# A change to a kernel

A Trainium2 kernel in raw Bass. Each change is traced through the code before it is run; then its result is given, and at the end why.

## The inputs

From the reference program:

~~~python
D_MODEL = 1024
BATCH = 1
SEQ = 512
DEPTH = 2
DEC_BATCH = 8
DEC_SEQ = 16
PAST_LEN = 512
CHUNK = 64
N_AB = (DEPTH + 1) // 2
N_ATT = DEPTH // 2
D_A = D_MODEL // 2
HEAD_A = 64
H_A = D_A // HEAD_A
DECAY_LORA = 64
AAA_LORA = 64
GATE_LORA = 128
A_COLS = 3 * D_A + DECAY_LORA + AAA_LORA + GATE_LORA
LNX_EPS = 64e-5
D_B = D_MODEL - D_A
GROUP_CH = 16
N_GROUPS = D_B // GROUP_CH
P_STATE = 64
AB_COLS = A_COLS + D_B
HEAD_DIM = 64
N_HEADS = D_MODEL // HEAD_DIM
N_KV = 4
GQ = N_HEADS // N_KV
WINDOW = 128
WIN_CHUNKS = WINDOW // CHUNK
WIN_BUF = min(WINDOW, PAST_LEN)
QKV_COLS = (N_HEADS + 2 * N_KV) * HEAD_DIM
SCALE = HEAD_DIM ** -0.5
D_FF = 4 * D_MODEL
RMS_EPS = 1e-6
kernel_name = 'hybrid_rwkv7_s5_swa_stream_step'
~~~

The reference program's inputs, by name, type and shape:

~~~text
x_prompt: float32 [1, 512, 1024]
x_sample: float32 [8, 16, 1024]
state_rwkv: float32 [1, 8, 8, 64, 64]
state_shift: float32 [1, 8, 1792]
state_ssm_re: float32 [1, 8, 32, 64]
state_ssm_im: float32 [1, 8, 32, 64]
cache_k: float32 [1, 8, 128, 4, 64]
cache_v: float32 [1, 8, 128, 4, 64]
norm_mix: float32 [2, 1024]
norm_ffn: float32 [2, 1024]
ab_w_in: float32 [1, 1024, 2304]
ab_mu: float32 [1, 1792]
rwkv_w0: float32 [1, 512]
rwkv_w2: float32 [1, 64, 512]
rwkv_a0: float32 [1, 512]
rwkv_a2: float32 [1, 64, 512]
rwkv_g2: float32 [1, 128, 512]
rwkv_k_k: float32 [1, 512]
rwkv_k_a: float32 [1, 512]
rwkv_r_k: float32 [1, 8, 64]
rwkv_lnx_w: float32 [1, 512]
rwkv_lnx_b: float32 [1, 512]
s5_lam_re: float32 [1, 32, 64]
s5_lam_im: float32 [1, 32, 64]
s5_log_dt: float32 [1, 32]
s5_b_re: float32 [1, 32, 64, 16]
s5_b_im: float32 [1, 32, 64, 16]
s5_c_re: float32 [1, 32, 16, 64]
s5_c_im: float32 [1, 32, 16, 64]
s5_d: float32 [1, 512]
s5_w_glu: float32 [1, 512, 512]
ab_w_out: float32 [1, 1024, 1024]
att_w_qkv: float32 [1, 1024, 1536]
att_q_norm: float32 [1, 64]
att_k_norm: float32 [1, 64]
att_sinks: float32 [1, 16]
att_w_out: float32 [1, 1024, 1024]
ffn_w1: float32 [2, 1024, 4096]
ffn_w2: float32 [2, 4096, 1024]
~~~

## The kernel

This version passes the check below. Parts that the changes do not touch are left out, as marked.

~~~python
from contextlib import ExitStack
import concourse.bass as bass
from concourse import mybir
F32 = mybir.dt.float32
F32R = mybir.dt.float32r
ALU = mybir.AluOpType
ACT = mybir.ActivationFunctionType
AX = mybir.AxisListType
P = 128
D = 1024
KT = D // P
NP_TOK, NB, ST = 512, 8, 16
T = NP_TOK + NB * ST
HALF = T // 2
NPAIR = 4
A_TILES = 14
ZW = 1 + NP_TOK + NB * (1 + ST)
CH = 64
NCH = NP_TOK // CH
# ... lines 20 to 23 left out
SLOT = 2048
FF_TILES = 16
KEYS = 80
# ... lines 27 to 30 left out
N_IN, N_OUT, N_FF, N_QKV = 9, 4, 8, 6
SLOTS = N_IN + N_OUT + 4 * N_FF + N_QKV + N_OUT + 4 * N_FF
# ... lines 33 to 46 stand in the diff
C_ID, C_ONE, C_BD, C_PS, C_SS = 0, 1, 2, 3, 4
C_I64 = 5 * P
# ... lines 49 to 51 left out
CST_COLS = C_RST + T
def hybrid_step(nc, xT, w, prm, cst, shift, w2a2, g2, wglu, bc5, h05, s0, ckT, cv, cko, cvo,
                y, o_shift, o_srw, o_prw, o_s5p, o_s5s, o_kv, o_ck, o_cv):
    with ExitStack() as ctx:
        def sb(name, shape, dt=F32, c=ctx):
            return c.enter_context(nc.sbuf_tensor(name, shape, dt))
        PS = ctx.enter_context(nc.psum_tensor("PS", [P, 8, 512], F32))
        X = sb("X", [P, KT, T])
        WR = sb("WR", [P, 2, SLOT])
        PR = sb("PR", [P, PRM_COLS])
        CS = sb("CS", [P, CST_COLS])
# ... lines 63 to 69 stand in the diff
            TT = sb("TT", [P, 5 * 256], F32, c0)
            W2 = sb("W2", [P, 512], F32, c0)
# ... lines 72 to 75 left out
        WH = sb("WH", [P, 2, SLOT], F32R)
        WL = sb("WL", [P, 2, SLOT], F32R)
        with ExitStack() as c1:
            HH = sb("HH", [P, FF_TILES, T], F32R, c1)
            HL = sb("HL", [P, FF_TILES, T], F32R, c1)
            XH = sb("XH", [P, KT, T], F32R, c1)
            XL = sb("XL", [P, KT, T], F32R, c1)
        XHB, XLB = HH[:, 0:KT], HH[:, KT:2 * KT]
        with ExitStack() as c3:
# ... lines 85 to 131 left out
                return Z[:, 4 + p, 0:T]
            def KAPPA(p):
# ... lines 134 to 171 stand in the diff
            return Z[:, 8 + p, 0:T]
        LS, ARS = O0, [AR2, AR1]
        def prm_col(name, i=0):
            return PR[:, PRM[name][0] + i:PRM[name][0] + i + 1]
# ... lines 176 to 179 left out
        IDN, ONES, BD = cstt(C_ID), cstt(C_ONE), cstt(C_BD)
# ... lines 181 to 190 left out
        def sem(name):
            return ctx.enter_context(nc.semaphore(name))
# ... lines 193 to 195 left out
        w_split = sem("w_split")
        wh_in = [sem("wh_in0"), sem("wh_in1")]
        unit_done = sem("unit_done")
        unit_evac = sem("unit_evac")
# ... lines 200 to 235 left out
                                                                   sem("ab_out"))
        qk_inv, qk_spread = sem("qk_inv"), sem("qk_spread")
# ... lines 238 to 244 stand in the diff
        stored = sem("stored")
        AO = N_IN + N_OUT + 4 * N_FF + N_QKV
# ... lines 247 to 249 left out
            def o(ins):
                n[0] += 1
                ins.then_inc(s, 1)
                eng.wait_ge(s, n[0])
            return o
        stages, at = {}, 0
# ... lines 256 to 260 left out
        def unit0(name):
            return 2 * stages[name][0]
        def end_unit(name):
            return 2 * sum(stages[name])
# ... lines 265 to 268 left out
        BANK = [0, 2, 4]
        LEVELS = [5, 5, 3]
        LV_PAIR = sum(LEVELS)
        TOK_ORDER, TOK_BANK = [4, 0, 1, 2, 3], [4, 5, 4, 5, 4]
# ... lines 273 to 338 left out
        def _(pool):
            def wslot(i):
                return w[i] if isinstance(i, int) else w[bass.ds(i, 1)].rearrange("a p c -> p (a c)")
            def split(r, k, reused):
                if reused:
                    pool.wait_ge(unit_done, 4 * k + (2 * r - 2))
                pool.dma_start(WH[:, r], wslot(2 * k + r)).then_inc(wh_in[r], 16)
                pool.wait_ge(w_in[r], 16 * k + 16)
                pool.wait_ge(wh_in[r], 16 * k + 16)
                nc.gpsimd.tensor_tensor(WL[:, r], WR[:, r], WH[:, r].bitcast(F32), ALU.subtract).then_inc(w_split, 2)
# ... lines 349 to 391 left out
            def rwkv():
# ... lines 393 to 400 left out
                for p in range(NPAIR):
# ... lines 402 to 409 left out
                    masked(2, TOK[:, 4, 2].rearrange("p (h k) -> p h k", h=2))
                    pool.wait_ge(au_ready, 3 * p + 1)
# ... lines 412 to 426 stand in the diff
            with pool.Fori(1, N_IN // 2) as i:
                for r in range(2):
                    split(r, i, True)
            split(0, N_IN // 2, True)
            pool.wait_ge(unit_done, 2 * N_IN)
# ... lines 432 to 436 left out
                s5_samples(j5)
            rwkv()
# ... lines 439 to 453 stand in the diff
                split(0, SLOTS // 2, True)
        @block.tensor
        def _(pe):
            mm, tr = nc.tensor.matmul, nc.tensor.transpose
            def norm(L):
                if L == 0:
                    pe.wait_ge(cst_in, 16)
                pe.wait_ge(sq_added, (KT - 1) * (L + 1))
# ... lines 462 to 469 left out
            def slot_as_ready(name, xh, xl, kt, wait, order, L=None):
                s0 = stages[name][0]
                pe.wait_ge(w_split, 2 * s0 + 2)
                wh = WH[:, s0 % 2].rearrange("p (k c) -> p k c", k=kt)
                wl = WL[:, s0 % 2].rearrange("p (k c) -> p k c", k=kt)
# ... lines 475 to 490 left out
            def slot(name, i, u, xh, xl, kt, bank0=0, between=None):
                s0 = stages[name][0]
                par = (s0 + u) % 2
                pe.wait_ge(w_split, 2 * i + 2 * (s0 + 1))
                wh = WH[:, par].rearrange("p (k c) -> p k c", k=kt)
                wl = WL[:, par].rearrange("p (k c) -> p k c", k=kt)
                for j in range(2):
                    bank = 2 * j if j or not bank0 else bank0
                    if (not isinstance(i, int) or 2 * (s0 + i) + j > 1) and bank < 4:
                        pe.wait_ge(unit_evac, 2 * i + (2 * s0 + j - 1))
                    for h in (range(2) if kt == KT else [j]):
                        out = PS[:, bank + (h if kt == KT else 0), 0:HALF]
                        cols = slice(h * HALF, (h + 1) * HALF)
                        wc = slice(j * P, (j + 1) * P) if kt == KT else slice(0, P)
                        for k in range(kt):
# ... lines 506 to 515 stand in the diff
                if wait:
                    slot_as_ready(name, xh, xl, kt, wait, order or range(kt), L)
                    slot(name, 1, 1, xh, xl, kt)
                with pe.Fori(1 if wait else 0, stages[name][1] // 2) as i:
                    for u in range(2):
                        slot(name, 2 * i + u, u, xh, xl, kt)
            def s5_front(j5):
                pe.wait_ge(m1t_ready, j5 + 1)
                for i in range(4):
                    ri, t2 = i // 2, i % 2
# ... lines 526 to 882 left out
            def rwkv():
# ... lines 884 to 892 left out
                for c in range(1, NCH):
                    chain(NPAIR - 1, c)
# ... lines 895 to 901 stand in the diff
                pe.wait_ge(unit_evac, unit0("qkv") + 4)
                pe.wait_ge(v_pad, 1)
                pe.wait_ge(qk_rms, 2)
                for n in range(lo, hi):
                    if n >= 4:
                        pe.wait_ge(vw_ready, n - 3)
                    for i in range(2):
                        if n < NCH:
                            last = tr(PS[:, 4 + n % 4, i * P:(i + 1) * P], VP[:, i, n * CH:n * CH + P], IDN)
                        else:
                            a = CH + NP_TOK + (n - NCH) * ST
                            last = tr(PS[0:ST, 4 + n % 4, i * P:(i + 1) * P], VP[:, i, a:a + ST], IDN)
                    last.then_inc(vw_tr, 1)
            def query_sums(p):
                pe.wait_ge(qk_sq, 2 * p + 4)
                for m in range(2):
                    for t in range(5):
# ... lines 919 to 945 stand in the diff
                        for g in range(4):
                            half, t2 = g % 2, g // 2
# ... lines 948 to 990 stand in the diff
                            g = 4 * (i % 2) + 2 * half
# ... lines 992 to 1003 stand in the diff
                    values(i - 3)
# ... lines 1005 to 1033 stand in the diff
                    if hf:
                        stage(f"up{l}1", XH, XL, KT)
# ... lines 1036 to 1039 left out
                    stage(f"dn{l}{hf}", HH, HL, FF_TILES, h_wait)
            slot_as_ready("in", XHB, XLB, KT, xn_wait(0), range(KT), 0)
# ... lines 1042 to 1048 left out
                    {1: ln_squares, 3: ln_back, 5: gate}[n](NPAIR - 1)
                xn_wait(1)(n)
# ... lines 1051 to 1060 stand in the diff
            o = sequencer(act, act_seq)
            fn = nc.scalar.activation
            def halves(bank):
                return PS[:, bank:bank + 2, 0:HALF]
            def h2(ap):
                return ap.rearrange("p (h t) -> p h t", h=2)
            def norm(L, n):
                xh = XHB if L == 0 else XH
                for k in range(KT):
                    if L == 0:
                        if k == 0:
                            act.wait_ge(params_in, 16)
                            fn(S5[:, 0], prm_cols("ldt"), ACT.Exp).then_inc(s5_fn, 1)
                        act.wait_ge(x_in[k], 16)
                    else:
                        act.wait_ge(unit_evac, NORM_UNIT[L](k))
                    fn(xh[:, k], X[:, k], ACT.Copy, scale=prm_col("g", 8 * L + k)).then_inc(xn_hi, 1)
# ... lines 1078 to 1084 stand in the diff
            def in_stage():
                s5_scalars()
                act.wait_ge(unit_evac, 6)
# ... lines 1088 to 1098 left out
            def s5_front(j5):
                for i in range(4):
                    ri, t2 = i // 2, i % 2
# ... lines 1102 to 1247 left out
            def ab_high(k):
# ... lines 1249 to 1251 left out
                else:
                    act.wait_ge(glu_out, k - 3)
                    fn(prompt_cols(XHB[:, k]), GO5[k - 4][:, :, 0:NCP], ACT.Copy, scale=0.25)
                    for h in range(2):
                        last = fn(sample_cols(XHB[:, k], h), GO5[k - 4][:, :, NCP + h * NB:NCP + (h + 1) * NB], ACT.Copy,
                                  scale=0.25)
# ... lines 1258 to 1269 left out
            def square(m):
                u0, t = unit0("qkv"), NORM_TILES[m]
                act.wait_ge(unit_evac, u0 + QKV_TILES.index(t) + 1)
                if m >= 2:
                    act.wait_ge(qk_sum, m - 1 if m < 4 else (m + 2) // 2)
                fn(SC[:, m % 2], Q[:, t] if t < 8 else KR[:, t - 8], ACT.Square).then_inc(qk_sq, 1)
            def key_root(m):
                act.wait_ge(qk_sum, m + 1)
                fn(h2(SC[:, 2 + m]), halves(4 + 2 * m), ACT.Sqrt, bias=prm_col("eps"), scale=1.0 / 64).then_inc(qk_rms, 1)
# ... lines 1279 to 1285 stand in the diff
                    act.wait_ge(vw_tr, n + 1)
                    if n < NCH:
                        fn(VW[:, n], PS[:, 4 + n % 4, 0:256], ACT.Copy).then_inc(vw_ready, 1)
# ... lines 1289 to 1359 stand in the diff
            act.dma_start(HB[:, :, 0], h05).then_inc(s5_in, 16)
            norm(0, 0)
            act.dma_start(o_ck, cko).then_inc(stored, 16)
            act.dma_start(o_cv, cvo).then_inc(stored, 16)
# ... lines 1364 to 1380 left out
        def _(dve):
# ... lines 1382 to 1384 left out
            M, A, S_ = ALU.mult, ALU.add, ALU.subtract
# ... lines 1386 to 1860 left out
            def ab_low(k):
# ... lines 1862 to 1864 left out
                else:
                    hi = XHB[:, k].bitcast(F32)
                    stt(prompt_cols(XLB[:, k]), GO5[k - 4][:, :, 0:NCP], 0.25, prompt_cols(hi), M, S_)
                    for h in range(2):
                        last = stt(sample_cols(XLB[:, k], h), GO5[k - 4][:, :, NCP + h * NB:NCP + (h + 1) * NB], 0.25,
                                   sample_cols(hi, h), M, S_)
                    last.then_inc(xn_lo, 1)
            def add_tiles(name, L):
                dve.wait_ge(unit_evac, unit0(name))
                for k in range(KT):
# ... lines 1875 to 1881 stand in the diff
            def add_halves_norm(name, L):
                u0 = unit0(name)
                dve.wait_ge(unit_evac, u0)
                for k in range(KT):
                    for j in range(2):
                        dve.wait_ge(unit_done, u0 + 2 * k + j + 1)
                        xk = X[:, k, j * HALF:(j + 1) * HALF]
                        tt(xk, PS[:, 2 * j, 0:HALF], xk, A).then_inc(unit_evac, 1)
# ... lines 1890 to 1898 left out
            def hidden(name, hidx):
                u0, b = unit0(name), FF_TILES * hidx
                with dve.Fori(0, FF_TILES // 2) as i:
                    for j in range(2):
                        dve.wait_ge(unit_done, 2 * i + (u0 + j + 1))
                        stt(h2(SC[:, j]), halves(2 * j), 0.0, h2(RSTD), ALU.max, M).then_inc(unit_evac, 1)
                        dve.wait_ge(h_hi, 2 * i + (b + j + 1))
                        m = bass.ds(2 * i + j, 1)
                        tt(HL[:, m].rearrange("p a t -> p (a t)"), SC[:, 2 + j],
                           HH[:, m].rearrange("p a t -> p (a t)").bitcast(F32), S_).then_inc(h_lo, 1)
            def key_norm(m):
                dve.wait_ge(qk_rms, m + 1)
                r = SC[:, 2 + m]
                o(v.reciprocal(r, r))
# ... lines 1913 to 1922 stand in the diff
                u0, tile = unit0("qkv"), QKV_TILES[j]
                dve.wait_ge(unit_done, u0 + j + 1)
                dst = Q[:, tile] if tile < 8 else (KR[:, tile - 8] if tile < 10 else VP[:, tile - 10, CH:CH + T])
                tt(h2(dst), halves(2 * (j % 2)), h2(RSTD), M).then_inc(unit_evac, 1)
            def dup_keys():
                dve.wait_ge(qk_ready, 2)
                for kv in range(4):
                    i, src = kv // 2, slice(64 * (kv % 2), 64 * (kv % 2) + 64)
                    for half in range(2):
# ... lines 1932 to 1977 stand in the diff
            def out_low(i):
                dve.wait_ge(o_hi, i + 1)
                ps, dst = o_tiles(i, XLB)
                _, hi = o_tiles(i, XHB)
                tt(dst, ps, hi.bitcast(F32), S_).then_inc(o_lo, 1)
            def qkv_attention():
                dve.wait_ge(unit_done, unit0("qkv"))
                v.memset(VP[:, :, 0:CH], 0.0).then_inc(v_pad, 1)
                qkv_evac(0)
                qkv_evac(1)
                qkv_evac(2)
                key_norm(0)
# ... lines 1990 to 2022 stand in the diff
                norm_low(0, 0, k)
            rstd(0)
# ... lines 2025 to 2035 left out
            add_tiles("ao", 3)
# ... lines 2037 to 2040 left out
SHAPES = [(P, KT, T), (P, A_TILES, 1 + NB), (NPAIR, P, NB, 64), (NPAIR, P, 64), (P, 2, NPR5), (P, 2, NPR5, NB),
# ... lines 2042 to 2058 left out
    return np.concatenate(tiles, axis=1).astype(np.float32)
def cols(a):
    return a.reshape(-1, P).T
def kernel(**inputs):
# ... lines 2063 to 2088 left out
    sinks = x["att_sinks"][0].reshape(4, 2, 2)
    parts = [cols(x["ab_mu"][0])]
    parts += [cols(x[n][0]) for n in ("rwkv_w0", "rwkv_a0", "rwkv_k_k", "rwkv_k_a")]
    parts += [cols(x["rwkv_r_k"][0].reshape(-1)), cols(x["rwkv_lnx_w"][0]), cols(x["rwkv_lnx_b"][0])]
    parts += [cols(x[n][l]) for l in range(2) for n in ("norm_mix", "norm_ffn")]
    parts += [np.tile(x["att_q_norm"][0], 2)[:, None], np.tile(x["att_k_norm"][0], 2)[:, None]]
# ... lines 2095 to 2101 stand in the diff
                    pairs(x["s5_c_im"][0].transpose(0, 2, 1))], axis=1)
    h05 = np.stack([pairs(x[n][0].transpose(1, 2, 0)) for n in ("state_ssm_re", "state_ssm_im")], axis=1)
    s0 = x["state_rwkv"][0].reshape(NB, NPAIR, 2, 64, 64).transpose(1, 2, 4, 0, 3)
    shift = np.zeros((P, A_TILES, 1 + NB), f)
    shift[:, :, 1:] = x["state_shift"][0].reshape(NB, A_TILES, P).transpose(2, 1, 0)
    ck, cv = x["cache_k"][0], x["cache_v"][0]
    ckT = np.tile(ck[:, 64:].transpose(3, 2, 0, 1), (2, 1, 1, 1))
    arrays = dict(
# ... lines 2110 to 2112 left out
        s0=s0.reshape(NPAIR, P, NB, 64), ckT=ckT, cv=cv[:, 64:].reshape(NB, 64, 256).transpose(1, 0, 2),
# ... lines 2114 to 2120 left out
    y, shift_o, srw, prw, s5p, s5s, kv, cko, cvo = [r.results[0][f"out_{i}"] for i in range(len(SHAPES))]
# ... lines 2122 to 2130 left out
        return np.concatenate([old.reshape(NB, 112, 4, 64), frames(i, 128, 128).reshape(NB, ST, 4, 64)], axis=1)[None]
# ... lines 2132 to 2136 left out
~~~

## The check

Each version is built for the chip and then run in the instruction-level simulator with its race detector on. The run must end, and the outputs must be finite and agree with the reference within bounds. A version can fail by a data race, a semaphore race, a deadlock, NaN or inf, wrong values, a read of memory that it has not written, or a refusal by the build. The simulator fills memory that was never written with NaN and refuses most reads of bytes that still belong to an earlier tile.

## Change 1, to the kernel above

~~~diff
--- before.py
+++ after.py
@@ -33,14 +33,14 @@
 AB_ORDER = [4, 5, 6, 7, 0, 1, 2, 3]
 QKV_TILES = [8, 9, 10, 11, 0, 1, 2, 3, 4, 5, 6, 7]
 NORM_TILES = [t for t in QKV_TILES if t < 10]
-UNITS = 18
-ATT_ORDER = list(range(14)) + [16, 14, 17, 15]
+UNITS, KV_UNITS, N_EARLY = 20, 5, 15
+GAPS = (18, 36, 57, 75, 96)
 IN_TILES = [12, 13, 14, 15, 16, 17, 0, 1, 4, 5, 8, 9, 2, 3, 6, 7, 10, 11]
 PRM = {}
 _at = 0
 for _name, _n in (("mu", 14), ("w0", 4), ("a0", 4), ("k_k", 4), ("k_a", 4), ("r_k", 4), ("lnw", 4), ("lnb", 4),
                   ("g", 32), ("qn", 1), ("kn", 1), ("eps", 1), ("eps_q", 1), ("eps_ln", 1), ("halfpi", 1), ("d5", 16), ("lre", 16),
-                  ("lim", 16), ("ldt", 16), ("sinkp", 16), ("sinks", 2), ("qrow", 64)):
+                  ("lim", 16), ("ldt", 16), ("sinkp", 16), ("sinks", 8), ("qrow", 64)):
     PRM[_name] = (_at, _n)
     _at += _n
 PRM_COLS = _at
@@ -63,7 +63,7 @@
         SC = sb("SC", [P, 4, T])
         ZL = sb("ZL", [P, A_TILES, 1 + NB])
         HP = sb("HP", [P, 8])
-        SK = sb("SK", [P, 18])
+        SK = sb("SK", [P, 24])
         KN = sb("KN", [P, 20])
         with ExitStack() as c0:
             GM = sb("GM", [P, 5 * 512], F32, c0)
@@ -134,38 +134,34 @@
                 return Z[:, 8 + p, 0:T]
         with ExitStack() as c7:
             sb("OUT_HI", [P, 6, T], F32, c7)
-            sb("OUT_LO", [P, KT + 2, T], F32, c7)
+            EEA = sb("EEA", [P, 2, T], F32, c7)
+            sb("OUT_LO", [P, 6, T], F32, c7)
+            KSA = sb("KSA", [P, 2, NB, KEYS], F32, c7)
             Q = sb("Q", [P, 8, T], F32, c7)
             KR = sb("KR", [P, 2, T], F32, c7)
             VP = sb("VP", [P, 2, CH + T], F32, c7)
             KD = sb("KD", [P, 4, NP_TOK], F32, c7)
             sb("REST", [P, 2 * KT * T - 8 * T - 2 * T - 2 * (CH + T) - 4 * NP_TOK], F32, c7)
-            KS = sb("KS", [P, 4, NB, KEYS], F32, c7)
+            KSB = sb("KSB", [P, 1, NB, KEYS], F32, c7)
             EEB = sb("EEB", [P, 2, T], F32, c7)
         XF = X[:, :, :].rearrange("p k t -> p (k t)")
-        PT = XF[:, 0:1024].rearrange("p (g q) -> p g q", g=8)
-        VW = XF[:, 1024:3072].rearrange("p (n c) -> p n c", n=NCH)
-        VS = XF[:, 3072:5120].rearrange("p (n c) -> p n c", n=NB)
+        VS = XF[:, 1024:3072].rearrange("p (n c) -> p n c", n=NB)
+        VW = XF[:, 3072:5120].rearrange("p (n c) -> p n c", n=NCH)
+        PT = VP[:, :, :].rearrange("p i t -> p (i t)")[:, 0:1024].rearrange("p (g q) -> p g q", g=8)
         XD = nc.dram_tensor("x_spill", (P, KT, T), F32, kind="Internal").ap()
         sc_flat = SC[:, 2:4].rearrange("p a t -> p (a t)")
         RQ = sc_flat[:, 1024:1104].rearrange("p (k c) -> p k c", k=4)
         SM = sc_flat[:, 1104:1200].rearrange("p (u a g) -> p u a g", u=2, a=6)
-        SPL = [CS[:, C_PS * P + 256 * k:C_PS * P + 256 * (k + 1)] for k in range(3)]
-        SPL.append(SC[:, 0:2].rearrange("p a t -> p (a t)")[:, 0:256])
-        qs_flat = SC[:, 2:4].rearrange("p a t -> p (a t)")[:, 0:1024]
-        QS = qs_flat.rearrange("p (k b c) -> p k b c", k=4, b=NB)
-        QSV = qs_flat.rearrange("p (k b a t) -> p k b a t", k=4, b=NB, a=2)
+        SPL = CS[:, C_PS * P:C_PS * P + 256]
+        QS = sc_flat[:, 0:1024].rearrange("p (k b c) -> p k b c", k=4, b=NB)
+        QSV = sc_flat[:, 0:1024].rearrange("p (k b a t) -> p k b a t", k=4, b=NB, a=2)
+        def KS(kv):
+            return KSA[:, kv % 2] if kv < 3 else KSB[:, 0]
         def ee(i):
-            return EEB[:, i % 2]
-        def score_bank(i):
-            return (4, 0, 2)[i % 3]
+            return (EEA if i < N_EARLY else EEB)[:, i % 2]
         def o_tiles(i, x):
-            u = ATT_ORDER[i]
-            if u < 16:
-                t, kv = u % 4, u // 4
-                return PS[:, 7, 0:256].rearrange("p (a q) -> p a q", a=2), x[:, 2 * kv:2 * kv + 2, t * P:(t + 1) * P]
-            a = NP_TOK + 64 * (u - 16)
-            return PS[:, 7, :].rearrange("p (a q) -> p a q", a=8), x[:, :, a:a + 64]
+            kv, t = i // KV_UNITS, i % KV_UNITS
+            return PS[:, 7, 0:256].rearrange("p (a q) -> p a q", a=2), x[:, 2 * kv:2 * kv + 2, t * P:(t + 1) * P]
         def LO(p):
             return Z[:, 4 + p, 0:T]
         def LC(p):
@@ -238,7 +234,7 @@
         qk_sq, qk_sum, qk_rms, qk_ready = sem("qk_sq"), sem("qk_sum"), sem("qk_rms"), sem("qk_ready")
         v_pad, kd_ready, cache_in, vw_tr, vw_ready = (sem("v_pad"), sem("kd_ready"), sem("cache_in"), sem("vw_tr"),
                                                       sem("vw_ready"))
-        qs_ready, ks_ready = sem("qs_ready"), sem("ks_ready")
+        qs_ready, ks_ready, ks_in = sem("qs_ready"), sem("ks_ready"), sem("ks_in")
         x_spilled = sem("x_spilled")
         sc_done, sm_sub, sm_exp, sm_p = sem("sc_done"), sem("sm_sub"), sem("sm_exp"), sem("sm_p")
         pt_tr, pt_ready, pv_done, o_hi, o_lo = sem("pt_tr"), sem("pt_ready"), sem("pv_done"), sem("o_hi"), sem("o_lo")
@@ -412,15 +408,6 @@
                     masked(1, AU[:, 4, :, 1])
                     if p + 1 < NPAIR:
                         beta_kappa(p + 1)
-            def new_keys():
-                pool.wait_ge(unit_done, end_unit("qkv"))
-                pool.wait_ge(qk_ready, 2)
-                pool.wait_ge(w_split, 2 * (AO + 1))
-                for kv in range(4):
-                    for half in range(2):
-                        o(nc.gpsimd.tensor_copy(KS[64 * half:64 * half + 64, kv, :, CH:KEYS],
-                                                KR[64 * (kv % 2):64 * (kv % 2) + 64, kv // 2, NP_TOK:T].rearrange("p (b t) -> p b t", b=NB)))
-                pool.engine_nop().then_inc(ks_ready, 1)
             split(0, 0, False)
             split(1, 0, False)
             pool.wait_ge(cst_in, 16)
@@ -439,15 +426,7 @@
             pool.wait_ge(gh_done, 2 * NPAIR)
             pool.wait_ge(ro_done, NPAIR)
             split(1, N_IN // 2, True)
-            with pool.Fori(N_IN // 2 + 1, AO // 2) as i:
-                for r in range(2):
-                    split(r, i, True)
-            split(0, AO // 2, True)
-            split(1, AO // 2, True)
-            new_keys()
-            split(0, AO // 2 + 1, True)
-            split(1, AO // 2 + 1, True)
-            with pool.Fori(AO // 2 + 1 + AO % 2, SLOTS // 2) as i:
+            with pool.Fori(N_IN // 2 + 1, SLOTS // 2) as i:
                 for r in range(2):
                     split(r, i, True)
             if SLOTS % 2:
@@ -506,10 +485,10 @@
                             mm(out, wh[:, k, wc], xh[:, k, cols], start=(k == 0), stop=False)
                             mm(out, wh[:, k, wc], xl[:, k, cols], start=False, stop=False)
                             last = mm(out, wl[:, k, wc], xh[:, k, cols], start=False, stop=(k == kt - 1))
-                        if between:
-                            if h == 1:
+                            if h == 1 and k == kt - 1 and between:
                                 last.then_inc(unit_done, 1)
-                            between(2 * j + h)
+                            if between:
+                                between(48 * j + 24 * h + 3 * k + 3)
                     if not between:
                         last.then_inc(unit_done, 1)
             def stage(name, xh, xl, kt, wait=None, order=None, L=None):
@@ -895,7 +874,7 @@
                 outputs(NPAIR - 1)
                 ln_mean(NPAIR - 1)
             def key_sums(n):
-                for m in range(2 if n == 1 else 0):
+                for m in range(2 if n == 48 else 0):
                     pe.wait_ge(qk_sq, m + 1)
                     halves(4 + 2 * m, BD, SC[:, m]).then_inc(qk_sum, 1)
             def value_rows(lo, hi):
@@ -919,27 +898,21 @@
                         at = 10 * m + 2 * t
                         last = mm(PS[:, 2, at:at + 2], SC[:, m, t * P:(t + 1) * P], BD[:, 0:P:64], start=True, stop=True)
                 last.then_inc(qk_sum, 1)
-            def query_back():
-                pe.wait_ge(qk_inv, 4)
-                for n in range(8):
-                    kv, a = n // 2, n % 2
-                    last = mm(PS[:, 2 + n // 4, (n % 4) * P:(n % 4 + 1) * P], SPL[kv][:, a * P:(a + 1) * P], IDN,
-                              start=True, stop=True)
-                    if n % 4 == 3:
-                        last.then_inc(qk_spread, 1)
+            def query_back(p):
+                pe.wait_ge(qk_inv, 2 * p + 2)
+                if p < 3:
+                    pe.wait_ge(unit_evac, unit0("qkv") + 2 * p + 7)
+                for a in range(2):
+                    last = mm(PS[:, 0 if p < 3 else 3, a * P:(a + 1) * P], SPL[:, a * P:(a + 1) * P], IDN, start=True, stop=True)
+                last.then_inc(qk_spread, 1)
             def scores(i):
-                u, b0 = ATT_ORDER[i], score_bank(i)
+                kv, t = i // KV_UNITS, i % KV_UNITS
                 if i == 0:
                     pe.wait_ge(vw_ready, NCH + NB)
                     pe.wait_ge(kd_ready, 1)
-                elif i == 1:
-                    pe.wait_ge(unit_evac, end_unit("qkv"))
-                elif i == 2:
-                    pe.wait_ge(qs_ready, 4)
-                elif i > 2:
-                    pe.wait_ge(sm_exp, i - 2)
-                if u < 16:
-                    t, kv = u % 4, u // 4
+                else:
+                    pe.wait_ge(sm_exp, i)
+                if t < 4:
                     pe.wait_ge(unit_evac, unit0("qkv") + 2 * kv + 6)
                     for c in range(2):
                         n = 2 * t + c
@@ -948,43 +921,35 @@
                             r = slice(64 * half, 64 * half + 64)
                             q = Q[r, 2 * kv + t2, n * CH:(n + 1) * CH]
                             if n == 0:
-                                last = mm(PS[0:64, b0 + half, t2 * P + 64:t2 * P + P], q, KD[r, kv, 0:CH],
+                                last = mm(PS[0:64, 4 + half, t2 * P + 64:t2 * P + P], q, KD[r, kv, 0:CH],
                                           start=True, stop=True)
                             else:
-                                last = mm(PS[64 * c:64 * c + 64, b0 + half, t2 * P:(t2 + 1) * P], q,
+                                last = mm(PS[64 * c:64 * c + 64, 4 + half, t2 * P:(t2 + 1) * P], q,
                                           KD[r, kv, (n - 1) * CH:(n + 1) * CH], start=True, stop=True)
                 else:
-                    pe.wait_ge(qs_ready, 4)
-                    pe.wait_ge(ks_ready, 1)
-                    pe.wait_ge(cache_in, 32)
-                    for half in range(2):
-                        r = slice(64 * half, 64 * half + 64)
-                        for b4 in range(4):
-                            sq = 4 * (u - 16) + b4
-                            for kv in range(4):
-                                last = mm(PS[32 * kv:32 * kv + 32, b0 + half, b4 * KEYS:(b4 + 1) * KEYS],
-                                          QS[r, kv, sq], KS[r, kv, sq], start=True, stop=True)
+                    pe.wait_ge(qs_ready, kv + 1)
+                    pe.wait_ge(ks_ready, kv + 1)
+                    pe.wait_ge(ks_in, 16 * max(kv + 1, 2))
+                    for b in range(NB):
+                        for half in range(2):
+                            r = slice(64 * half, 64 * half + 64)
+                            last = mm(PS[32 * (b % 4):32 * (b % 4) + 32, 4 + half, (b // 4) * KEYS:(b // 4 + 1) * KEYS],
+                                      QS[r, kv, b], KS(kv)[r, b], start=True, stop=True)
                 last.then_inc(sc_done, 1)
             def transposes(i):
-                u = ATT_ORDER[i]
+                kk = P if i % KV_UNITS < 4 else KEYS
                 pe.wait_ge(sm_p, i + 1)
                 if i >= 1:
                     pe.wait_ge(pt_ready, i)
-                if u < 16:
-                    for g in range(4):
-                        last = tr(PS[:, 6, g * P:(g + 1) * P], ee(i)[:, g * P:(g + 1) * P], IDN)
-                else:
-                    for g in range(8):
-                        last = tr(PS[0:KEYS, (6, score_bank(i))[g // 4], (g % 4) * P:(g % 4 + 1) * P],
-                                  ee(i)[:, g * KEYS:(g + 1) * KEYS], IDN)
+                for g in range(4):
+                    last = tr(PS[0:kk, 6, g * P:(g + 1) * P], ee(i)[:, g * kk:(g + 1) * kk], IDN)
                 last.then_inc(pt_tr, 1)
             def values(i):
-                u = ATT_ORDER[i]
+                kv, t = i // KV_UNITS, i % KV_UNITS
                 pe.wait_ge(pt_ready, i + 1)
                 if i >= 1:
                     pe.wait_ge(o_lo, i)
-                if u < 16:
-                    t, kv = u % 4, u // 4
+                if t < 4:
                     for c in range(2):
                         for half in range(2):
                             out = PS[64 * half:64 * half + 64, 7, 0:256].rearrange("p (a c q) -> p a c q", a=2, c=2)
@@ -992,12 +957,13 @@
                             last = mm(out[:, :, c], VW[:, 2 * t + c, kv * 64:kv * 64 + 64],
                                       PT[:, g:g + 2, c * 64:c * 64 + 64], start=True, stop=True)
                 else:
-                    for b4 in range(4):
+                    pe.wait_ge(cache_in, 16)
+                    for b in range(NB):
                         for half in range(2):
-                            out = PS[64 * half:64 * half + 64, 7, :].rearrange("p (a b q) -> p a b q", a=8, b=4)
-                            for kv in range(4):
-                                last = mm(out[:, 2 * kv:2 * kv + 2, b4], VS[0:KEYS, 4 * (u - 16) + b4, kv * 64:kv * 64 + 64],
-                                          PT[0:KEYS, half * 4 + b4, 32 * kv:32 * kv + 32], start=True, stop=True)
+                            out = PS[64 * half:64 * half + 64, 7, 0:256].rearrange("p (a b q) -> p a b q", a=2, b=NB)
+                            last = mm(out[:, :, b], VS[0:KEYS, b, kv * 64:kv * 64 + 64],
+                                      PT[0:KEYS, 4 * (i % 2) + 2 * half + b // 4, 32 * (b % 4):32 * (b % 4) + 32],
+                                      start=True, stop=True)
                 last.then_inc(pv_done, 1)
             def attend(i):
                 if i >= 3:
@@ -1005,29 +971,64 @@
                 if i >= 2:
                     transposes(i - 2)
                 scores(i)
-            def query_gap(p, n):
-                if n == 0:
+            def gap(p, n):
+                if n not in GAPS:
+                    return
+                if n == GAPS[0]:
                     query_sums(p)
-                if n == 1:
+                if n == GAPS[1]:
                     pe.wait_ge(qk_rms, p + 3)
+                if n == GAPS[3]:
+                    query_back(p)
+                attend(KV_UNITS * p + GAPS.index(n))
+            def ao_part(j, ks):
+                s0 = stages["ao"][0]
+                wh = WH[:, s0 % 2].rearrange("p (k c) -> p k c", k=KT)
+                wl = WL[:, s0 % 2].rearrange("p (k c) -> p k c", k=KT)
+                wc = slice(j * P, (j + 1) * P)
+                for k in ks:
+                    pe.wait_ge(o_lo, KV_UNITS * (k // 2 + 1))
+                    for h in range(2):
+                        out, cols = PS[:, 2 * j + h, 0:HALF], slice(h * HALF, (h + 1) * HALF)
+                        mm(out, wh[:, k, wc], XHB[:, k, cols], start=(k == 0), stop=False)
+                        mm(out, wh[:, k, wc], XLB[:, k, cols], start=False, stop=False)
+                        last = mm(out, wl[:, k, wc], XHB[:, k, cols], start=False, stop=(k == KT - 1))
+                    if k == KT - 1:
+                        last.then_inc(unit_done, 1)
             def qkv_attention():
                 slot_as_ready("qkv", XH, XL, KT, xn_wait(3), range(KT), 2)
                 slot("qkv", 1, 1, XH, XL, KT, between=key_sums)
-                slot("qkv", 2, 2, XH, XL, KT, between=lambda n: value_rows(0, NCH if n == 1 else 0))
+                slot("qkv", 2, 2, XH, XL, KT, between=lambda n: value_rows(0, NCH if n == 48 else 0))
                 value_rows(NCH, NCH + NB)
-                for i in range(3, N_QKV):
-                    slot("qkv", i, i, XH, XL, KT, between=lambda n: query_gap(i - 3, n))
+                for p in range(3):
+                    slot("qkv", 3 + p, 3 + p, XH, XL, KT, between=lambda n: gap(p, n))
+                pe.wait_ge(w_split, 2 * AO + 2)
+                ao_part(0, (0, 1))
                 query_sums(3)
-                attend(0)
-                attend(1)
-                query_back()
-                for i in range(2, UNITS):
-                    attend(i)
-                values(15)
-                transposes(16)
-                values(16)
-                transposes(17)
+                attend(15)
+                ao_part(0, (2, 3))
+                attend(16)
+                query_back(3)
+                attend(17)
+                pe.wait_ge(qk_rms, 6)
+                pe.wait_ge(qs_ready, 4)
+                ao_part(1, (0, 1))
+                attend(18)
+                ao_part(1, (2, 3))
+                attend(19)
+                ao_part(0, (4, 5))
                 values(17)
+                transposes(18)
+                ao_part(1, (4, 5))
+                values(18)
+                transposes(19)
+                values(19)
+                ao_part(0, (6, 7))
+                ao_part(1, (6, 7))
+                slot("ao", 1, 1, XHB, XLB, KT)
+                with pe.Fori(1, N_OUT // 2) as i:
+                    for u in range(2):
+                        slot("ao", 2 * i + u, u, XHB, XLB, KT)
             def mlp(l, n):
                 stage(f"up{l}0", XH, XL, KT, xn_wait(n), L=n - 1)
                 for hf in range(2):
@@ -1051,10 +1052,6 @@
             stage("out", XHB, XLB, KT, ab_wait, AB_ORDER)
             mlp(0, 2)
             qkv_attention()
-            def o_wait(k):
-                if k == 0:
-                    pe.wait_ge(o_lo, 18)
-            stage("ao", XHB, XLB, KT, o_wait)
             mlp(1, 4)
         @block.scalar
         def _(act):
@@ -1078,7 +1075,7 @@
                     if k >= 2:
                         act.wait_ge(sq_added, (KT - 1) * L + max(1, k - 2))
                     fn(SC[:, k % 2], X[:, k], ACT.Square).then_inc(sq_ready, 1)
-                    if L == 2:
+                    if L == 2 and k > 0:
                         act.dma_start(XD[:, k], X[:, k]).then_inc(x_spilled, 16)
                 act.wait_ge(norm_sum, L + 1)
                 fn(h2(RSTD), halves(4), ACT.Sqrt, bias=prm_col("eps"), scale=1.0 / D).then_inc(rms_ready, 1)
@@ -1279,7 +1276,7 @@
             def query_root(p):
                 act.wait_ge(qk_sum, p + 3)
                 if p > 0:
-                    act.wait_ge(qk_inv, p)
+                    act.wait_ge(qk_inv, 2 * p)
                 fn(KN[:, :], PS[:, 2, 0:20], ACT.Sqrt, bias=prm_col("eps_q")).then_inc(qk_rms, 1)
             def value_rows(lo, hi):
                 for n in range(lo, hi):
@@ -1289,71 +1286,72 @@
                     else:
                         fn(VS[CH:KEYS, n - NCH], PS[0:ST, 4 + n % 4, 0:256], ACT.Copy).then_inc(vw_ready, 1)
             def exps(i):
-                u, b0 = ATT_ORDER[i], score_bank(i)
-                sm = [SM[:, i % 2, a] for a in range(6)]
+                kv, t = i // KV_UNITS, i % KV_UNITS
+                kk = P if t < 4 else KEYS
+                sm = [SM[:, i % 2, a, 0:4] for a in range(6)]
                 act.wait_ge(sm_sub, i + 1)
-                if u < 16:
-                    if i >= 2:
-                        act.wait_ge(pt_tr, i - 1)
-                    fn(sm[3][:, 0:4], sm[2][:, 0:4], ACT.Exp)
-                    for g in range(4):
-                        c = 10 * (g % 2) + 2 * (u % 4) + g // 2
-                        last = fn(ee(i)[:, g * P:(g + 1) * P], PS[:, b0 + g // 2, (g % 2) * P:(g % 2 + 1) * P], ACT.Exp,
-                                  bias=sm[1][:, g:g + 1], scale=RQ[:, u // 4, c:c + 1], accum_out=sm[4][:, g:g + 1])
-                    last.then_inc(sm_exp, 1)
-                else:
-                    fn(sm[3], sm[2], ACT.Exp)
-                    fn(ee(i), ee(i), ACT.Exp).then_inc(sm_exp, 1)
+                if i >= 2:
+                    act.wait_ge(pt_tr, i - 1)
+                fn(sm[3], sm[2], ACT.Exp)
+                for g in range(4):
+                    c = 10 * (g % 2) + 2 * t + g // 2
+                    last = fn(ee(i)[:, g * kk:(g + 1) * kk], PS[:, 4 + g // 2, (g % 2) * kk:(g % 2 + 1) * kk], ACT.Exp,
+                              bias=sm[1][:, g:g + 1], scale=RQ[:, kv, c:c + 1] if t < 4 else 1.0, accum_out=sm[4][:, g:g + 1])
+                last.then_inc(sm_exp, 1)
             def transposed(i):
-                u = ATT_ORDER[i]
+                kk, g = P if i % KV_UNITS < 4 else KEYS, 4 * (i % 2)
                 act.wait_ge(pt_tr, i + 1)
-                if u < 16:
-                    g = 4 * (i % 2)
-                    if i >= 2:
-                        act.wait_ge(pv_done, i if ATT_ORDER[i - 1] >= 16 else i - 1)
-                    fn(PT[:, g:g + 4].rearrange("p g q -> p (g q)"), PS[:, 6, :], ACT.Copy).then_inc(pt_ready, 1)
-                else:
-                    act.wait_ge(pv_done, i)
-                    fn(PT[0:KEYS, 0:4].rearrange("p g q -> p (g q)"), PS[0:KEYS, 6, :], ACT.Copy)
-                    fn(PT[0:KEYS, 4:8].rearrange("p g q -> p (g q)"), PS[0:KEYS, score_bank(i), :], ACT.Copy).then_inc(pt_ready, 1)
+                if i == 0:
+                    act.wait_ge(stored, 16 * 7)
+                if i >= 2:
+                    act.wait_ge(pv_done, i - 1)
+                fn(PT[0:kk, g:g + 4].rearrange("p g q -> p (g q)"), PS[0:kk, 6, :], ACT.Copy).then_inc(pt_ready, 1)
             def out_high(i):
                 act.wait_ge(pv_done, i + 1)
                 ps, dst = o_tiles(i, XHB)
                 fn(dst, ps, ACT.Copy).then_inc(o_hi, 1)
+            def cached_keys(kv):
+                act.dma_start(KS(kv)[:, :, 0:CH], ckT[:, kv]).then_inc(ks_in, 16)
             def qkv_attention():
                 square(0)
                 square(1)
-                act.wait_ge(x_spilled, 16 * KT)
+                act.wait_ge(x_spilled, 16 * (KT - 1))
                 act.wait_ge(xn_lo, 4 * KT)
                 act.dma_start(VS[0:CH, :, :], cv).then_inc(cache_in, 16)
+                cached_keys(0)
+                cached_keys(1)
                 key_root(0)
                 key_root(1)
                 value_rows(0, NCH)
                 square(2)
                 value_rows(NCH, NCH + NB)
-                square(3)
                 act.wait_ge(qk_ready, 2)
                 act.dma_start(o_kv[:, 0], KR[:, :, T - 256:T]).then_inc(stored, 16)
                 act.dma_start(o_kv[:, 1], VP[:, :, CH + T - 256:CH + T]).then_inc(stored, 16)
-                for p in range(3):
-                    query_root(p)
-                    square(4 + 2 * p)
-                    square(5 + 2 * p)
-                query_root(3)
-                act.wait_ge(unit_done, end_unit("qkv"))
-                act.dma_start(KS[:, :, :, 0:CH], ckT).then_inc(cache_in, 16)
-                for k in range(UNITS):
-                    if k >= 3:
-                        out_high(k - 3)
-                    if k >= 2:
-                        transposed(k - 2)
-                    exps(k)
-                out_high(15)
-                transposed(16)
-                out_high(16)
-                transposed(17)
+                for i in range(UNITS):
+                    p, n = i // KV_UNITS, i % KV_UNITS
+                    if n == 0:
+                        square(3 + 2 * p)
+                    if i >= 3:
+                        out_high(i - 3)
+                    if i >= 2:
+                        transposed(i - 2)
+                    if n == 0:
+                        query_root(p)
+                    exps(i)
+                    if n == 2 and p < 3:
+                        square(4 + 2 * p)
+                    if i == 5:
+                        cached_keys(2)
+                    if i == 15:
+                        act.wait_ge(unit_done, end_unit("qkv"))
+                        cached_keys(3)
                 out_high(17)
-                for k in range(KT):
+                transposed(18)
+                out_high(18)
+                transposed(19)
+                out_high(19)
+                for k in range(1, KT):
                     act.dma_start(X[:, k], XD[:, k]).then_inc(x_in[k], 16)
             act.dma_start(ZL[:, :, :], shift).then_inc(z_edge, 16)
             act.dma_start(BC[:, :, :, :], bc5).then_inc(s5_in, 16)
@@ -1875,7 +1873,7 @@
                     u = unit0(name) + k
                     dve.wait_ge(unit_done, u + 1)
                     xk = h2(X[:, k])
-                    if name == "ao":
+                    if name == "ao" and k > 0:
                         dve.wait_ge(x_in[k], 32)
                     tt(xk, halves(2 * (k % 2)), xk, A).then_inc(unit_evac, 1)
                     norm_low(L, NORM_AT[L], k)
@@ -1913,10 +1911,12 @@
                 stt(KR[:, m], KR[:, m], prm_col("kn"), r, M, M).then_inc(qk_ready, 1)
             def query_inv(p):
                 dve.wait_ge(qk_rms, p + 3)
-                o(v.reciprocal(RQ[:, p], KN[:, :]))
-                if p == 3:
-                    dve.wait_ge(qk_sum, 6)
-                tt(SPL[p].rearrange("p (a h c) -> p a h c", a=2, h=2),
+                v.reciprocal(RQ[:, p], KN[:, :]).then_inc(qk_inv, 1)
+            def spread_in(p):
+                dve.wait_ge(qk_inv, 2 * p + 1)
+                if p > 0:
+                    dve.wait_ge(qk_spread, p)
+                tt(SPL.rearrange("p (a h c) -> p a h c", a=2, h=2),
                    RQ[:, p].rearrange("p (a t h) -> p a t h", a=2, h=2)[:, :, 4].unsqueeze(3).broadcast_to((P, 2, 2, 64)),
                    prm_cols("qrow").unsqueeze(1).unsqueeze(1).broadcast_to((P, 2, 2, 64)), M).then_inc(qk_inv, 1)
             def qkv_evac(j):
@@ -1932,46 +1932,46 @@
                         last = ts(KD[64 * half:64 * half + 64, kv], KR[src, i, 0:NP_TOK],
                                   prm_col("qn")[src], None, M)
                 last.then_inc(kd_ready, 1)
-            def sample_queries():
-                for kv in range(4):
-                    dve.wait_ge(qk_spread, kv // 2 + 1)
-                    tt(QSV[:, kv].rearrange("p b a t -> p a b t"),
-                       Q[:, 2 * kv:2 * kv + 2, NP_TOK:T].rearrange("p a (b t) -> p a b t", b=NB),
-                       PS[:, 2 + kv // 2, 256 * (kv % 2):256 * (kv % 2) + 256].rearrange("p (a b t) -> p a b t", a=2, b=NB), M).then_inc(qs_ready, 1)
+            def new_keys(kv):
+                if kv == 2:
+                    dve.wait_ge(sc_done, KV_UNITS)
+                if kv == 3:
+                    dve.wait_ge(unit_done, end_unit("qkv"))
+                for half in range(2):
+                    last = v.tensor_copy(KS(kv)[64 * half:64 * half + 64, :, CH:KEYS],
+                                         KR[64 * (kv % 2):64 * (kv % 2) + 64, kv // 2, NP_TOK:T].rearrange("p (b t) -> p b t", b=NB))
+                last.then_inc(ks_ready, 1)
+            def sample_queries(p):
+                dve.wait_ge(qk_spread, p + 1)
+                tt(QSV[:, p].rearrange("p b a t -> p a b t"),
+                   Q[:, 2 * p:2 * p + 2, NP_TOK:T].rearrange("p a (b t) -> p a b t", b=NB),
+                   PS[:, 0 if p < 3 else 3, 0:256].rearrange("p (a b t) -> p a b t", a=2, b=NB), M).then_inc(qs_ready, 1)
             def unit_views(i):
-                u, b0 = ATT_ORDER[i], score_bank(i)
-                g1, kk, ng = (2, P, 4) if u < 16 else (4, KEYS, 8)
-                kv = u // 4
-                sink = (SK[:, 4 * kv:4 * kv + 4].rearrange("p (a b) -> p a b", a=2) if u < 16
-                        else SK[:, 16:18].unsqueeze(2).broadcast_to((P, 2, 4)))
-                ps = PS[:, b0:b0 + 2, 0:g1 * kk].rearrange("p h (a k) -> p h a k", a=g1)
-                sm = [SM[:, i % 2, a, 0:ng].rearrange("p (h a) -> p h a", h=2) for a in range(6)]
-                e = ee(i)[:, 0:ng * kk].rearrange("p (h a k) -> p h a k", h=2, a=g1)
-                return ps, sink, sm, e, (P, 2, g1, kk)
+                kv, kk = i // KV_UNITS, P if i % KV_UNITS < 4 else KEYS
+                sink = (SK[:, 4 * kv:4 * kv + 4].rearrange("p (a b) -> p a b", a=2) if kk == P
+                        else SK[:, 16 + 2 * kv:18 + 2 * kv].unsqueeze(2).broadcast_to((P, 2, 2)))
+                ps = PS[:, 4:6, 0:2 * kk].rearrange("p h (a k) -> p h a k", a=2)
+                sm = [SM[:, i % 2, a, 0:4].rearrange("p (h a) -> p h a", h=2) for a in range(6)]
+                e = ee(i)[:, 0:4 * kk].rearrange("p (h a k) -> p h a k", h=2, a=2)
+                return ps, sink, sm, e, (P, 2, 2, kk)
             def less_max(i):
-                u, b0 = ATT_ORDER[i], score_bank(i)
+                kv, t = i // KV_UNITS, i % KV_UNITS
                 ps, sink, sm, e, shape = unit_views(i)
                 dve.wait_ge(sc_done, i + 1)
-                if u < 16 and u % 4 == 0:
+                if t == 0:
                     for half in range(2):
-                        pv = PS[0:64, b0 + half, 0:256].rearrange("p (a k) -> p a k", a=2)
+                        pv = PS[0:64, 4 + half, 0:256].rearrange("p (a k) -> p a k", a=2)
                         last = v.memset(pv[:, :, 0:64], -1e30)
                     o(last)
                 o(v.tensor_reduce(sm[0], ps, AX.X, ALU.max))
-                if u < 16:
-                    o(tt(sm[0], sm[0], RQ[:, u // 4].rearrange("p (a t h) -> p t h a", a=2, h=2)[:, u % 4], M))
+                if t < 4:
+                    dve.wait_ge(qk_inv, 2 * kv + 1)
+                    o(tt(sm[0], sm[0], RQ[:, kv].rearrange("p (a t h) -> p t h a", a=2, h=2)[:, t], M))
                 o(stt(sm[1], sm[0], -1.0, sink, M, ALU.min))
-                if u < 16:
-                    tt(sm[2], sm[1], sink, S_).then_inc(sm_sub, 1)
-                else:
-                    tt(sm[2], sm[1], sink, S_)
-                    dve.wait_ge(pt_tr, i - 1)
-                    tt(e, ps, sm[1].unsqueeze(3).broadcast_to(shape), A).then_inc(sm_sub, 1)
+                tt(sm[2], sm[1], sink, S_).then_inc(sm_sub, 1)
             def over_sum(i):
                 ps, sink, sm, e, shape = unit_views(i)
                 dve.wait_ge(sm_exp, i + 1)
-                if ATT_ORDER[i] >= 16:
-                    o(v.tensor_reduce(sm[4], e, AX.X, A))
                 o(tt(sm[4], sm[4], sm[3], A))
                 o(v.reciprocal(sm[5], sm[4]))
                 tt(e, e, sm[5].unsqueeze(3).broadcast_to(shape), M).then_inc(sm_p, 1)
@@ -1990,33 +1990,38 @@
                 qkv_evac(3)
                 key_norm(1)
                 dup_keys()
+                new_keys(0)
+                new_keys(1)
                 qkv_evac(4)
                 qkv_evac(5)
-                for p in range(3):
-                    query_inv(p)
-                    qkv_evac(6 + 2 * p)
-                    qkv_evac(7 + 2 * p)
-                query_inv(3)
-                less_max(0)
-                less_max(1)
-                over_sum(0)
-                sample_queries()
-                for k in range(2, UNITS):
-                    if k >= 3:
-                        out_low(k - 3)
-                    less_max(k)
-                    over_sum(k - 1)
-                over_sum(17)
-                out_low(15)
-                out_low(16)
+                for i in range(UNITS):
+                    p, n = i // KV_UNITS, i % KV_UNITS
+                    if n == 0 and p > 0:
+                        qkv_evac(5 + 2 * p)
+                    if n == 2 and p < 3:
+                        qkv_evac(6 + 2 * p)
+                    if i >= 3:
+                        out_low(i - 3)
+                    if n == 0:
+                        query_inv(p)
+                    if n == (3 if p < 3 else 2):
+                        sample_queries(p)
+                    less_max(i)
+                    over_sum(i)
+                    if n == 1:
+                        spread_in(p)
+                    if i in (5, 15):
+                        new_keys(2 + i // 15)
                 out_low(17)
+                out_low(18)
+                out_low(19)
             dve.wait_ge(z_edge, 16)
             v.tensor_copy(Z[:, :, 0:1], ZL[:, :, 0:1])
             zt = Z[:, :, 1 + NP_TOK:ZW].rearrange("p a (b t) -> p a b t", b=NB)
             v.tensor_copy(zt[:, :, :, 0], ZL[:, :, 1:1 + NB])
             dve.wait_ge(params_in, 16)
             o(ts(HP[:, :], PR[:, PRM["w0"][0]:PRM["w0"][0] + 8], 0.5, None, M))
-            o(ts(SK[:, :], PR[:, PRM["sinkp"][0]:PRM["sinkp"][0] + 18], -1.0, None, M))
+            o(ts(SK[:, :], PR[:, PRM["sinkp"][0]:PRM["sinkp"][0] + 24], -1.0, None, M))
             steps = s5_scalars()
             next(steps)
             for k in range(KT):
@@ -2095,7 +2100,7 @@
     parts += [const(1e-6), const(64e-6), const(64e-5), const(np.pi / 2), d5, pairs(x["s5_lam_re"][0]), pairs(x["s5_lam_im"][0]),
               pairs(np.broadcast_to(x["s5_log_dt"][0][:, None], (32, 64)))]
     parts += [np.broadcast_to(sinks.transpose(0, 2, 1).reshape(1, 16), (P, 16)),
-              np.broadcast_to(sinks[:, :, None, :], (4, 2, ST, 2)).reshape(P, 2),
+              np.broadcast_to(sinks.transpose(1, 0, 2)[None, :, None], (4, 2, ST, 4, 2)).reshape(P, 8),
               np.broadcast_to(x["att_q_norm"][0].reshape(1, 64), (P, 64))]
     prm = np.concatenate(parts, axis=1)
     bc5 = np.stack([pairs(x["s5_b_re"][0]), pairs(x["s5_b_im"][0]), pairs(x["s5_c_re"][0].transpose(0, 2, 1)),
~~~

### Trace

1. Hunks in order.
   - Constants: UNITS=20, KV_UNITS=5, N_EARLY=15, GAPS; `sinks` grows to 8 columns and SK to 24.
   - Layout: EEA and KSA enter the 16T before Q, KS shrinks to KSB, PT moves into VP, VS/VW swap inside X, one SPL, and QS is SC[2:4].
   - Semaphores and Pool: `ks_in` is new; Pool's `new_keys` goes and its split loop is merged.
   - PE: `between` fires per k; query_back, scores, transposes and values are per kv (banks 0/3, 4-5, 6, 7); `gap` and `ao_part` are new, and the `ao` stage is unrolled.
   - ACT: tile 0 is not spilled; exps/transposed are unified; a 20-step loop has per-kv key DMAs.
   - DVE: spread_in, new_keys, sample_queries and the 20-step loop. Host: the sink table.

2. Layout. OUT_HI 6T + EEA 2T + OUT_LO 6T + KSA 2·8·80=1280=2T gives 16T, so Q still starts at HL. Q through REST is 16T, so KSB (1T) and EEB (2T) lie on XH. The tail shrinks from 4T+2T to 1T+2T; PR and SK grow by 24 bytes each. EEA is XHB tiles 6,7 and KSA is XLB tiles 6,7, which only units 15-19 fill. ee(14) is transposed before values(15), and out_high(15) waits `pv_done` 16. The last KSA read is scores(14), before out_low(15). Both close.

3. Are KSB/EEB written while XH still feeds qkv? exps(15) waits sm_sub 16, from sc_done 16, and scores(15) follows the last qkv matmul on PE, whose matmuls complete in program order. cached_keys(3) and new_keys(3) wait `end_unit("qkv")`. Closed.

4. X. XF[:,1024:5120] lies in tiles 1..7; tile 0 is columns 0..639 and stays untouched. Spills number 7 and the wait is `16 * (KT - 1)`. Reload is range(1,KT), and add_tiles waits x_in only for k>0. XD[:,0] is neither written nor read. Reloads follow out_high(19), whose pv_done 20 covers all VS/VW reads.

5. PT in VP. PT takes 1024 of 1408 columns. Transposes of VP finish before scores(0) by `vw_ready, NCH + NB`. The o_kv DMA reads VP, and transposed(0) waits `stored` 112. Is seven the complete count? Four increments are printed (o_ck, o_cv, two o_kv); the stores of the other outputs are left out. A count of three there makes the wait exact; the printed lines neither confirm nor contradict it. It stays as a residual risk.

6. Gap arithmetic. 48j+24h+3k+3 gives 3..96 in steps of 3. 18 is j0,h0,k5; 36 is j0,h1,k3; 57 is j1,h0,k2; 75 is j1,h1,k0; 96 is the end. All five occur. For key_sums and value_rows, 48 is the end of j0, as old n=1 was. unit_done rises once per j, at h=1,k=7.

7. Bank 2: query_sums(p) at 18 writes it during j0. It waits qk_sq 2p+4, so square(2p+3) ran after evac(2p+5), an odd unit in banks 2-3. For p=1 that is evac(7), DVE's first act at i=5. Unit j1 overwrites the sums only after gap 36's `qk_rms, p + 3`. Closed.

8. Bank 0: query_back(p) at 75 waits unit_evac u0+2p+7, that is evac(6), (8), (10), done at i=2, 7, 12. Does slot 4's j0 overwrite it before sample_queries(0) reads? Its own wait is only u0+7. But gap 96 runs attend(4), whose scores wait `qs_ready, kv + 1`. The same holds for attend(9) and attend(14). Closed.

9. Does ao_part(0) start in banks 0-1 without a unit_evac wait? attend(14) ran transposes(12), needing sm_p 13; over_sum(12) follows evac(10) on DVE. sample_queries(2) is covered by qs_ready 3. ao_part(1) waits qk_rms 6 and qs_ready 4, and evac(11) precedes qk_sq 10. The Trainium skill's PSUM page says a first_mm clears bits only in its own bank and written quadrants; while banks 0-1 hold an open group, other starts are in 2, 3, 4-7. Closed.

10. SC squares. Squares run at i=0:3, 2:4, 5:5, 7:6, 10:7, 12:8, 15:9. square(4) waits qk_sum 3, square(6) 4, square(8) and (9) 5, so each half is read before reuse. QS is SC flat 0..1023, RQ 1024..1103, SM 1104..1199, disjoint; key_norm finished before QS is written.

11. Deadlock walk at i=5. PE: slot 4 j0 needs evac(6), then query_sums(1) needs square(5), needing evac(7), needing unit 7 done at slot 3's end. DVE does evac(7) before out_low(2). ACT does square(5), then out_high(2) on pv_done 3 from attend(5), then transposed(3), query_root(1). DVE query_inv(1) then less_max(5). No cycle. First trips: scores(0) needs kd and vw only; scores(1) sm_exp 1; transposes(0) sm_p 1, before values(0) in attend(3).
    Tail: query_back(3) needs qk_inv 8 from spread_in(3) at i=16, before attend(17). DVE's sample_queries(3) at i=17 is before less_max(17). ao_part needs o_lo 15 after attend(19), given by out_low(14) at i=17; 20 comes after values(19). Closed.

12. Keys. ks_in: the first two DMAs are waited together at 32, and the third is issued after exps(5), behind scores(4). The fourth follows exps(15), behind PE's wait for 48 in scores(14). Partial counts therefore cannot mix, the hazard the DMA page warns of. KSA[0] is rewritten by cached_keys(2) after sm_sub 6, which follows sc_done 6; new_keys(2) waits sc_done 5. 2+i//15 gives 2 and 3, and ks_ready reaches 4. DMA and DVE write columns 0:64 and 64:80.

13. Same-engine reads: spread_in and less_max wait qk_inv 2p+1, meeting the Vector page's warning that DRAIN does not make a read-after-write safe. sample_queries waits qk_spread, reached by PE only after unit_evac 2kv+6. KN is reused after qk_inv 2p. One SPL is reused after qk_spread p. KR is read after dup_keys' qk_ready 2. Closed.

14. Values. A sample score for b lands on partitions 32(b%4), group 2·half+b//4. The transpose places keys on 80 partitions, and values reads `4 * (i % 2) + 2 * half + b // 4` at column 32(b%4). Output is (a,b,q)=2·8·16=256, matching columns 512:640. Sinks: rows (b%4,a,t), columns (kv,half); SK slice 16+2kv matches. QS is pre-scaled, so exp scale 1.0 is right, and accum_out supplies the sum formerly reduced. cache_in 16 guards VS.

15. Weights. AO=51; split n waits unit_done 2(n-1), and ao_part uses parity 1 after w_split 104. slot("ao",1) waits 106, and its j0 waits for ao unit 0 evacuated. The Fori gives slots 2,3. Pool's loop 5..42 plus slot 86 makes 87. Deleted Pool waits served only its key copies.

16. Weighing. No printed line yields a fault. The riskiest access is PT over VP, closed by the `stored` wait if seven is the total at that point; next is bank 0, closed by qs_ready in the fifth unit. Forecast: the version should pass, with the left-out store counts as the main doubt.

Verdict before the run: it passes the check (chance of passing: 80 in 100).

### Result

The version passed the check. It also gave the right result on a Trainium2 chip.

## Why change 1 passed

A near version deadlocked:

~~~text
DeadlockException: Deadlock detected!
simulate(): machine quiescent with 9 timeline(s) still parked — deadlock:
  Core 0: PE waits for DVE, DVE waits for ACT, ACT waits for PE.
  The program has branches, so an instruction said to be still to come may never run.
  Core 0: PE is stuck at I-7852 (EventSemaphore, just before kernel.py:993): qs_ready (Sem229) is 3 and must be >= 4. DVE I-12863 (TensorTensor, kernel.py:1946) would add 1, but comes 1 instruction after I-12861, where DVE is stuck.
[cut]
~~~

From that version to this one:

~~~diff
--- before.py
+++ after.py
@@ -2005,5 +2005,5 @@
                     if n == 0:
                         query_inv(p)
-                    if n == 3:
+                    if n == (3 if p < 3 else 2):
                         sample_queries(p)
                     less_max(i)
~~~

The most fragile point is the tail, where the fourth sample-query product meets PE's output projection. After `attend(17)` PE executes `pe.wait_ge(qs_ready, 4)` before `ao_part(1, (0, 1))`, because `sample_queries(3)` reads bank 3 and `ao_part(1, ...)` overwrites it.

With `if n == 3`, `sample_queries(3)` comes at i=18, behind `out_low(15)`. That waits `o_hi` 16 from `out_high(15)`, which waits `pv_done` 16 from `values(15)`. PE issues `values(15)` in `attend(18)`, after its own wait.

The message prints this cycle: PE waits for DVE, DVE for ACT, ACT for PE, with `qs_ready` at 3 and 4 needed. The missing DVE `TensorTensor` comes one instruction after the one where DVE is stuck. That the stuck instruction is the one in `out_low(15)` is likely; the message does not name its function.

`if n == (3 if p < 3 else 2)` moves the product to i=17. There it follows `out_low(14)`, whose `values(14)` is issued in `attend(17)`, and `query_back(3)` comes before `attend(17)`. Both precede PE's wait, so `qs_ready` reaches 4. The deciding rule comes from the code: an increment must not stand behind work that the waiting queue issues only after its wait. The run passed in the simulator, and separately on the chip.

The trace in hindsight. The forecast was right. Step 11 decided it: it places `query_back(3)` before `attend(17)` and `sample_queries(3)` at i=17. It did not trace the cycle that i=18 would form through `out_low(15)`, `out_high(15)` and `values(15)`, and step 16 ranked PT over VP and bank 0 as riskier.

Step 11 is false in "scores(0) needs kd and vw only": with t=0 and kv=0 it also waits `unit_evac` for `unit0("qkv") + 6`. That does not alter the outcome.

Step 5 rested on left-out increments of `stored`. The result shows that 112 is reached; it does not by itself print which seven stores are counted.

To carry over. When an in-order queue gains a wait between software-pipelined steps, follow the producing increment back through every earlier wait on its own queue, and check that none needs work the waiting queue issues only later, above all in the last trips where the steady pattern changes.
